# A change to a kernel

A Trainium2 kernel in raw Bass. Each change is traced through the code before it is run; then its result is given, and at the end why.

## The inputs

From the reference program:

~~~python
D_MODEL = 1024
BATCH = 1
SEQ = 512
DEPTH = 2
HEAD_DIM = 64
NSA_HEADS = 8
NSA_KV_GROUPS = 2
NSA_WIDTH = NSA_HEADS * HEAD_DIM
ROPE_DIM = HEAD_DIM // 4
ROPE_THETA = 500000.0
CMP_LEN = 32
CMP_STRIDE = 16
CMP_HIDDEN = 128
SLC_LEN = 64
SLC_TOP = 16
WINDOW = 512
Q_BLOCK = 64
FORCE_SCORE = 1.0e4
NEG_INF = -1.0e30
SGU_WIDTH = 256
SGU_GROUPS = 4
SGU_CHUNK = 128
S5_WIDTH = 256
S5_GROUP_CH = 16
S5_GROUPS = S5_WIDTH // S5_GROUP_CH
S5_STATE = 64
MOE_GROUPS = 4
MOE_EXPERTS_PER_GROUP = 8
MOE_EXPERTS = MOE_GROUPS * MOE_EXPERTS_PER_GROUP
MOE_TOPK = 2
EXPERT_HIDDEN = 512
MOE_BLOCK = 128
RMS_EPS = 1e-6
KV_WIDTH = NSA_KV_GROUPS * HEAD_DIM
IN_PROJ_WIDTH = NSA_WIDTH + 6 * KV_WIDTH + 3 * NSA_HEADS + 2 * SGU_WIDTH + S5_WIDTH + 3 * D_MODEL
kernel_name = "hybrid_nsa_sgu_s5_hiermoe"
~~~

The reference program's inputs, by name, type and shape:

~~~text
x: float32 [1, 512, 1024]
positions: int32 [1, 512]
norm_mix_g: float32 [2, 1024]
w_in: float32 [2, 1024, 5144]
cmp_pos_k: float32 [2, 32, 64]
cmp_pos_v: float32 [2, 32, 64]
cmp_k_w1: float32 [2, 2048, 128]
cmp_k_w2: float32 [2, 128, 64]
cmp_v_w1: float32 [2, 2048, 128]
cmp_v_w2: float32 [2, 128, 64]
w_attn_o: float32 [2, 512, 1024]
sgu_norm_g: float32 [2, 256]
sgu_w: float32 [2, 4, 128, 128]
sgu_b: float32 [2, 4, 128]
w_sgu_o: float32 [2, 256, 1024]
s5_a_re: float32 [2, 16, 64]
s5_a_im: float32 [2, 16, 64]
s5_log_step: float32 [2, 16]
s5_b_re: float32 [2, 16, 64, 16]
s5_b_im: float32 [2, 16, 64, 16]
s5_c_re: float32 [2, 16, 16, 64]
s5_c_im: float32 [2, 16, 16, 64]
s5_d: float32 [2, 256]
s5_glu_w: float32 [2, 256, 256]
s5_glu_b: float32 [2, 256]
w_s5_o: float32 [2, 256, 1024]
w_mix_o: float32 [2, 1024, 1024]
norm_ffn_g: float32 [2, 1024]
router_group_w: float32 [2, 1024, 4]
router_group_b: float32 [2, 4]
router_expert_w: float32 [2, 1024, 32]
router_expert_b: float32 [2, 32]
expert_w_gate: float32 [2, 32, 1024, 512]
expert_w_up: float32 [2, 32, 1024, 512]
expert_w_down: float32 [2, 32, 512, 1024]
norm_final_g: float32 [1024]
~~~

## The kernel

This version passes the check below. Parts that the changes do not touch are left out, as marked.

~~~python
from contextlib import ExitStack
import numpy as np
import concourse.bass as bass
from concourse import mybir
F32 = mybir.dt.float32
I32 = mybir.dt.int32
F32R = mybir.dt.float32r
ALU = mybir.AluOpType
ACT = mybir.ActivationFunctionType
AX = mybir.AxisListType.X
P = 128
D = 1024
S = 512
L = 2
NT = S // P
ND = D // P
H, G, R, DH = 8, 2, 4, 64
NCMP = 31
HALF_ROPE = 8
N_EXP, N_GRP, E_PER = 32, 4, 8
HID = 512
NH = HID // P
CAP = 64
SG = 4
NCH = 8
EPS = 1e-6
NEG = -1.0e30
MAGIC = 12582912.0
TWO_PI = 2.0 * np.pi
# ... lines 30 to 32 left out
PI_SAFE = 3.1415925
SMALL = dict(gmix=(0, 8), gffn=(8, 8), a_re=(16, 8), a_im=(24, 8), lstep=(32, 8), d=(40, 2), glub=(42, 2),
             sgub=(44, 4), w2v=(48, 64), w2k=(112, 128), posk=(240, 32), posv=(272, 32), wnsa=(304, 192))
N_SMALL = 496
C_IDENT, C_ROT, C_CAUSAL, C_CADD, C_C01, C_FREQ = 0, 128, 256, 384, 512, 640
N_CONST = 641
M_TRI, M_ONES, M_IOTA, M_DESC32, M_BASE, M_DESC4 = 0, 128, 256, 320, 352, 384
N_MCONST = 388
O_X = 0
O_XN = 4096
O_HT = 8192
O_SLAB = 12288
O_GATE = 24576
O_KS = 36864
O_KW = 37888
O_KC = 38912
O_V = 41984
O_Z = 43104
O_OACC = 45152
O_YST = 47200
O_XS = 48224
O_S5 = 49248
N_BRANCH = 3072
O_CONST = 50272
O_ROPE = O_CONST + N_CONST
O_SMALL = O_ROPE + 1024
O_BBT = O_SMALL + N_SMALL
O_STAT = O_BBT + 512
N_STAT = 192
O_END = O_STAT + N_STAT
assert O_YST + N_BRANCH == O_CONST and O_END <= 53215
SLAB = 4096
N_SLAB = 15
S_GATE, S_ATT, S_SGU, S_MIX = 5, 11, 12, 13
J_HT, J_SGU, J_S5, J_KC, J_KS, J_Q, J_V, J_GATE, J_MIX, J_H2 = 0, 8, 12, 14, 16, 18, 22, 26, 50, 58
J_END = 66
TAIL = [("mix", 0, 1), ("mix", 1, 1), ("h", 0, 0), ("h", 0, 1), ("mix", 2, 1), ("h", 1, 0), ("h", 1, 1), ("mix", 3, 1),
        ("h", 2, 0), ("h", 2, 1), ("h", 3, 0), ("h", 3, 1)]
J_TAIL = J_MIX + NT
assert J_TAIL + len(TAIL) == J_END
N_ATT = 2 * NT * H
CRED = 2
def build(nc, io):
    ctx = ExitStack()
    with ctx:
        def sem(name):
            return ctx.enter_context(nc.semaphore(name))
        arena = ctx.enter_context(nc.sbuf_tensor("arena", [P, O_END - N_BRANCH], F32))
        with nc.sbuf_tensor("branch", [P, N_BRANCH], F32) as branch:
            pass
        split = ctx.enter_context(nc.sbuf_tensor("split_rows", [P, N_BRANCH], F32R))
        ps = ctx.enter_context(nc.psum_tensor("ps", [P, 8, 512], F32))
        def view(off, *dims):
            n = int(np.prod(dims))
            if O_YST <= off < O_CONST:
                a = branch[:, off - O_YST:off - O_YST + n]
            elif off >= O_CONST:
                a = arena[:, off - N_BRANCH:off - N_BRANCH + n]
            else:
                a = arena[:, off:off + n]
            if len(dims) == 1:
# ... lines 94 to 116 left out
        O_CW = O_KC + 2048
# ... lines 118 to 172 left out
        A = O_KS
# ... lines 174 to 192 left out
        before = view(A, NT, 32); A += 128
# ... lines 194 to 219 left out
        def gf(n):
            return small["gffn"].unsqueeze(2).to_broadcast([P, ND, n])
        def build_pair(i):
            return nc.vector.tensor_tensor(sel.rearrange("p t (b c) -> p t b c", b=2),
                                           iota.unsqueeze(1).unsqueeze(1).to_broadcast([P, NT, 2, CAP]),
                                           slot[:, bass.ds(2 * i, 2), :].rearrange("p e t -> p t e").unsqueeze(3)
                                           .to_broadcast([P, NT, 2, CAP]), ALU.is_equal)
        BANK_BACK = [5, 7]
        BANK_P, BANK_S, BANK_T, BANK_O = [0, 1], [2, 3], [4, 5], [6, 7]
# ... lines 229 to 233 left out
            def _(sp):
                sp.dma_start(x, io["x"].rearrange("b (t p) d -> p (b t) d", p=P)).then_inc(s["pro_in"], 16)
                sp.dma_start(cst, io["consts"]).then_inc(s["pro_in"], 16)
                sp.dma_start(pos_i, io["positions"].to_broadcast([P, S])).then_inc(s["pro_in"], 16)
            @block.vector
            def _(dve):
                dve.wait_ge(s["pro_in"], 48)
                n = 0
                def link(ins):
                    nonlocal n
                    ins.then_inc(s["pro_dve"], 1)
                    n += 1
                    dve.wait_ge(s["pro_dve"], n)
                link(nc.vector.tensor_copy(rr, pos_i))
                link(nc.vector.tensor_scalar(ang, rr, freq, None, ALU.mult))
                reduce_angle(nc, link, ang, kk, rr, r2)
            @block.scalar
            def _(act):
                act.wait_ge(s["pro_dve"], 2 + N_REDUCE)
                nc.scalar.activation(rope_sin, rr, ACT.Sin).then_inc(s["pro_act"], 1)
                nc.scalar.activation(rope_cos, r2, ACT.Sin).then_inc(s["pro_act"], 1)
                act.wait_ge(s["pro_act"], 2)
        names = ("small_in", "bparam_in", "sgu_in", "cglu_in", "router_in", "mconst_in", "slab_in0", "slab_in1", "slab_in2",
                 "chain_dve", "chain_act", "chain_pool", "sumsq_ready", "var_ready", "sd_ready", "xn_ready",
                 "step_ready", "lam_ready", "mag_ready", "angle_ready", "sincos_ready",
                 "planes_clear", "bb_ready", "bb_done", "bb_evac", "proj_done", "proj_free",
                 "vsq_ready", "vvar_ready", "vsd_ready", "vn_ready", "sgu_w_ready", "mixed_done", "mixed_evac", "ysT_done", "ysT_evac",
                 "bu_done", "twist_read", "h_ready", "y_done", "rot_done", "rope_done", "y1_ready", "gelu_done",
                 "glu_done", "glu_read", "s5_done", "hidden_done", "hid_ready", "ckv_done", "ckv_ready", "cs_done", "cs_read",
                 "cexp_in", "cexp_done", "cp_ready", "ct_done", "ct_evac", "oc_done", "oc_evac",
                 "scores_done", "max_done", "exp_done", "tr_done", "pt_evac", "pv_done", "o_evac",
                 "oT_done", "oT_evac", "outp_done", "merge_done", "nsa_tanh", "nsa_ready",
                 "rt_done", "rt_read", "gexp_in", "gexp_done", "e2_in", "e2_done", "sel_ready", "rank_done", "route_done",
                 "x_gathered", "sel_built", "xe_ready", "gu_done", "silu_done", "hid_done", "hT_done", "hT_read",
                 "down_done", "y_read", "y_lo_ready", "pair_zero", "selw_ready", "slot_weight", "table_in", "selT_done", "selT_read", "back_done", "back_added",
                 "we0g", "we0u", "we0d", "we1g", "we1u", "we1d")
        s.update({n: sem(n) for n in names})
        slab_in = [s["slab_in0"], s["slab_in1"], s["slab_in2"]]
        w_in_sem = [[s["we0g"], s["we0u"], s["we0d"]], [s["we1g"], s["we1u"], s["we1d"]]]
        over_names = ("ov_shift", "ov_weights", "ov_sel", "ov_gathered", "ov_xe", "ov_gu", "ov_selw", "ov_selT",
                      "ov_silu", "ov_hid", "ov_hT", "ov_hT_read", "ov_selT_read", "ov_down", "ov_y", "ov_back", "ov_added")
        so = {n: sem(n) for n in over_names}
        over_sems = list(so.values())
        layer_sems = [s[n] for n in names]
        with nc.Fori(0, L) as layer:
            def row(ap):
                return ap[bass.ds(layer, 1)].rearrange("l p n -> (l p) n")
            def expert_rows(ap, e, k):
                return ap[bass.ds(layer, 1), bass.ds(e, 1)].rearrange("l e (k p) n -> p (l e k) n", p=P, k=k)
            with nc.Block() as block:
                @block.sync
                def _(sp):
                    sp.dma_start(view(O_SMALL, N_SMALL), row(io["small"])).then_inc(s["small_in"], 16)
                    sp.dma_start(view(O_YST, 512), row(io["bparam"])).then_inc(s["bparam_in"], 16)
                    sp.dma_start(view(O_GATE + 10240, 768), row(io["sgup"])).then_inc(s["sgu_in"], 16)
                    free = {3: (s["proj_done"], J_S5), 4: (s["proj_done"], J_KS), 5: (s["proj_done"], J_KS + 4),
                            6: (s["proj_done"], J_GATE), 7: (s["hidden_done"], 2), 14: (s["outp_done"], ND)}
                    for k in range(8, 14):
                        free[k] = (s["proj_done"], J_GATE + 4 * (k - 8) + 4)
                    for k in range(N_SLAB):
                        if k in free:
                            sp.wait_ge(*free[k])
                        if k == 4:
                            sp.wait_ge(s["ysT_done"], 2)
                            sp.dma_start(view(O_OACC, 1024), row(io["cglu"])).then_inc(s["cglu_in"], 16)
                        src = io["dense"][bass.ds(layer, 1), k].rearrange("l p n -> (l p) n")
                        sp.dma_start(view(slab[k % 3], SLAB), src).then_inc(slab_in[k % 3], 16)
                    sp.wait_ge(s["merge_done"], ND)
                    load_expert(nc, sp, io, expert_rows, 0, 0, w_gate, w_up, w_down, w_in_sem)
                    sp.wait_ge(s["outp_done"], ND)
                    sp.dma_start(view(O_KS + N_MCONST, 324), row(io["router"])).then_inc(s["router_in"], 16)
                    sp.dma_start(mc, io["mconsts"]).then_inc(s["mconst_in"], 16)
                    sp.wait_ge(s["proj_done"], J_END - 4)
                    load_expert(nc, sp, io, expert_rows, 1, 1, w_gate, w_up, w_down, w_in_sem)
                    with sp.Fori(0, N_EXP // 2 - 1) as i:
                        for b in range(2):
                            e = 2 * i + 2 + b
                            sp.wait_ge(s["gu_done"], 2 * i + b + 1 + CRED)
                            sp.dma_start(w_gate[b], expert_rows(io["expert_w_gate"], e, ND)).then_inc(w_in_sem[b][0], 16)
                            sp.dma_start(w_up[b], expert_rows(io["expert_w_up"], e, ND)).then_inc(w_in_sem[b][1], 16)
                            sp.wait_ge(s["down_done"], 2 * i + b + 1 + CRED)
                            sp.dma_start(w_down[b], expert_rows(io["expert_w_down"], e, NH)).then_inc(w_in_sem[b][2], 16)
                @block.tensor
                def _(pe):
                    def wait_slab(k):
                        pe.wait_ge(slab_in[k % 3], 16 * (k // 3 + 1))
                    def bank_p(n):
                        if n >= 2:
                            pe.wait_ge(s["proj_free"], n - 1)
                        return ps[:, BANK_P[n % 2], :]
                    def feature_job(n, w, col):
                        out = bank_p(n)
                        for k in range(ND):
                            last = nc.tensor.matmul(out, w[:, k, col:col + P], hT[:, k, :], start=(k == 0), stop=(k == ND - 1))
                        last.then_inc(s["proj_done"], 1)
                    def token_job(n, w, lo, hi, t):
                        out = bank_p(n)
                        for k in range(ND):
                            last = nc.tensor.matmul(out[:, 0:hi - lo], hT[:, k, t * P:(t + 1) * P], w[:, k, lo:hi],
                                                    start=(k == 0), stop=(k == ND - 1))
                        last.then_inc(s["proj_done"], 1)
                    def value_job(t):
                        out = bank_p(J_V + t)
                        for k in range(ND):
                            nc.tensor.matmul(out[:, 0:256], hT[:, k, t * P:(t + 1) * P], W[0][:, k, 256:S], start=(k == 0), stop=(k == ND - 1))
                        for k in range(ND):
                            last = nc.tensor.matmul(out[:, 256:280], hT[:, k, t * P:(t + 1) * P], wnsa[:, k, :],
                                                    start=(k == 0), stop=(k == ND - 1))
                        last.then_inc(s["proj_done"], 1)
                    def transpose_x(n, t, half):
                        out = bank_p(n)
                        for d in range(4):
                            f = (4 * half + d) * P
                            last = nc.tensor.transpose(out[:, d * P:(d + 1) * P], xn[:, t, f:f + P], ident)
                        last.then_inc(s["proj_done"], 1)
                    W = [view(slab[k % 3], ND, S) for k in range(3)]
                    for t in range(NT):
                        pe.wait_ge(s["xn_ready"], t + 1)
                        for half in range(2):
                            transpose_x(J_HT + 2 * t + half, t, half)
                    pe.wait_ge(s["proj_free"], ND)
                    wait_slab(0)
                    for t in range(NT):
                        token_job(J_SGU + t, W[0], 0, S, t)
                    pe.wait_ge(s["bb_ready"], 1)
                    for J in range(2):
                        for ri in range(2):
                            last = nc.tensor.transpose(ps[:, BANK_T[0], (2 * J + ri) * P:(2 * J + ri + 1) * P],
                                                       bbar[:, ri, 4 * J:4 * J + 4, :].rearrange("p a b -> p (a b)"), ident)
                    last.then_inc(s["bb_done"], 1)
                    wait_slab(1)
                    for c in range(2):
                        feature_job(J_S5 + c, W[1], c * P)
                    pe.wait_ge(s["vn_ready"], NT)
                    pe.wait_ge(s["sgu_w_ready"], 1)
                    for g in range(SG):
                        last = nc.tensor.matmul(ps[:, BANK_S[g // 2], (g % 2) * 256:(g % 2 + 1) * 256], sgu_w[:, g, :],
                                                vn[:, :, g * 64:(g + 1) * 64], start=True, stop=True)
                        last.then_inc(s["mixed_done"], 1)
                    for c in range(2):
                        feature_job(J_KC + c, W[1], 256 + c * P)
                    pe.wait_ge(s["mixed_evac"], SG)
                    pe.wait_ge(s["bb_evac"], 1)
                    for c in range(2):
                        for t in range(NT):
                            last = nc.tensor.transpose(ps[:, BANK_T[c], t * P:(t + 1) * P], ys[:, t, c * P:(c + 1) * P], ident)
                        last.then_inc(s["ysT_done"], 1)
                    def s5_input(j):
                        J, r = j // 4, 32 * (j % 4)
                        if j == 0:
                            pe.wait_ge(s["proj_free"], J_S5 + 2)
                        else:
                            pe.wait_ge(s["twist_read"], j)
                        for ri in range(2):
                            last = nc.tensor.matmul(ps[:, BANK_S[ri], :], bbT[r:r + 32, J, ri, :], xsT[r:r + 32, J, :],
                                                    start=True, stop=True, tile_position=(r, 0))
                        last.then_inc(s["bu_done"], 1)
                    def s5_output(j):
                        J, r = j // 4, 32 * (j % 4)
                        if j == 0:
                            pe.wait_ge(s["cglu_in"], 16)
                        pe.wait_ge(s["h_ready"], j + 1)
                        for ri in range(2):
                            last = nc.tensor.matmul(ps[r:r + 32, BANK_O[J], :], cc[:, ri, j, :], s5_ab[j % 2][ri],
                                                    start=(ri == 0), stop=(ri == 1), tile_position=(0, r))
                        last.then_inc(s["y_done"], 1)
                    def rotate(n):
                        pe.wait_ge(s["proj_free"], J_KS + n + 1)
                        if n < 2:
                            pe.wait_ge(s["ysT_evac"], 2)
                        else:
                            pe.wait_ge(s["rope_done"], n - 1)
                        raw = q_rot[:, n, :] if n < 2 else q_plain[:, n - 2, :]
                        nc.tensor.matmul(ps[:, BANK_T[n % 2], :], rot, raw, start=True, stop=True).then_inc(s["rot_done"], 1)
                    def hidden(i):
                        wait_slab(4)
                        w = view(slab[1] + 2048 * i, 16, P)
                        pe.wait_ge(s["rope_done"], 5 + i)
                        for l in range(0, 32, 2):
                            last = nc.tensor.matmul(ps[:, BANK_T[i], 0:93].rearrange("p (a b) -> p a b", a=3), w[:, l // 2, :],
                                                    c_in[i][:, :, l:l + 16 * 30 + 1:16], start=(l == 0), stop=(l == 30))
                        last.then_inc(s["hidden_done"], 1)
                    units = {0: [0], 1: [1], 2: [2], 3: [3], 4: [4], 5: [5]}
                    for u in range(10):
                        if u < NCH:
                            s5_input(u)
                        if u < 6:
                            if u in (0, 4):
                                wait_slab(2 + u // 4)
                            feature_job(J_KS + u, W[2 if u < 4 else 0], (u % 4) * P)
                        elif u == 6:
                            for t in range(2):
                                value_job(t)
                        elif u == 7:
                            for t in range(2, NT):
                                value_job(t)
                        elif u == 8:
                            pe.wait_ge(s["planes_clear"], 4)
                            hidden(0)
                        else:
                            hidden(1)
                        if 1 <= u <= 6:
                            rotate(u - 1)
                        if 1 <= u <= NCH:
                            s5_output(u - 1)
                    filled = [0]
                    def fill(m):
                        for _ in range(m):
                            if filled[0] >= 24 * ND:
                                return
                            n, k = divmod(filled[0], ND)
                            if k == 0:
                                if n % 4 == 0:
                                    wait_slab(S_GATE + n // 4)
                                fill.out = bank_p(J_GATE + n)
                            w = view(slab[(S_GATE + n // 4) % 3], ND, S)
                            last = nc.tensor.matmul(fill.out, w[:, k, (n % 4) * P:(n % 4 + 1) * P], hT[:, k, :],
                                                    start=(k == 0), stop=(k == ND - 1))
                            if k == ND - 1:
                                last.then_inc(s["proj_done"], 1)
                            filled[0] += 1
                    fill(4)
                    pe.wait_ge(s["gelu_done"], 2)
                    for m in range(2):
                        for k in range(2):
                            last = nc.tensor.matmul(ps[:, BANK_S[m], :], glu_w[:, k, m * P:(m + 1) * P], xsT[:, k, :],
                                                    start=(k == 0), stop=(k == 1))
                        last.then_inc(s["glu_done"], 1)
                    pe.wait_ge(s["hid_ready"], 2)
                    nc.tensor.matmul(ps[:, BANK_T[0], 0:64], small["w2k"], k_hid.rearrange("p a b -> p (a b)"),
                                     start=True, stop=True)
                    for g in range(G):
                        last = nc.tensor.matmul(ps[:, BANK_T[1], g * 64:(g + 1) * 64],
                                                v_hid[:, g].rearrange("p a b -> p (a b)"), small["w2v"],
                                                start=True, stop=True)
                    last.then_inc(s["ckv_done"], 1)
                    fill(8)
                    pe.wait_ge(s["ckv_ready"], 1)
                    pe.wait_ge(s["glu_read"], 2)
                    for t in range(NT):
                        for h in range(H):
                            col = (t % 2) * 256 + h * 32
                            last = nc.tensor.matmul(ps[:, BANK_S[t // 2], col:col + 32], q_plain[:, h % 4, t * P:(t + 1) * P],
                                                    k_cmp[:, h // 4, :], start=True, stop=True)
                    last.then_inc(s["cs_done"], 1)
                    fill(12)
                    pe.wait_ge(s["cp_ready"], 1)
                    for b in range(2):
                        for i in range(4):
                            t, g = 2 * b + i // 2, i % 2
                            last = nc.tensor.transpose(ps[:, BANK_T[b], i * P:(i + 1) * P],
                                                       c_sc[:, t, g * R:(g + 1) * R, :].rearrange("p a b -> p (a b)"), ident)
                        last.then_inc(s["ct_done"], 1)
                    fill(3)
                    for t in range(NT):
                        pe.wait_ge(s["ct_evac"], t // 2 + 1)
                        if t >= 2:
                            pe.wait_ge(s["oc_evac"], t - 1)
                        for g in range(G):
                            i = (t % 2) * 2 + g
                            last = nc.tensor.matmul(ps[:, BANK_O[t % 2], g * 256:(g + 1) * 256],
                                                    probT[t // 2][:, i * P:(i + 1) * P], v_cmp[:, g, :], start=True, stop=True)
                        last.then_inc(s["oc_done"], 1)
                    pe.wait_ge(s["rope_done"], 6)
                    pe.wait_ge(s["oc_evac"], NT)
                    def step_of(i):
                        return i // 32, (i // 8) % NT, i % 8
                    def scores(i):
                        br, t, h = step_of(i)
                        n = (t + 1) * P
                        if i >= 2:
                            pe.wait_ge(s["exp_done"], i - 1)
                        keys = (k_sel, k_win)[br]
                        out = ps[:, BANK_S[i % 2], 0:n]
                        nc.tensor.matmul(out, q_rot[:, h % 4, t * P:(t + 1) * P], keys[:, h // 4, 0:n], start=True, stop=False)
                        nc.tensor.matmul(out[:, t * P:n], ident, causal, start=False, stop=True).then_inc(s["scores_done"], 1)
                    def transposes(i):
                        t = step_of(i)[1]
                        pe.wait_ge(s["exp_done"], i + 1)
                        if i >= 2:
                            pe.wait_ge(s["pt_evac"], i - 1)
                        for b in range(t + 1):
                            last = nc.tensor.transpose(ps[:, BANK_T[i % 2], b * P:(b + 1) * P], prob[i % 2][:, b * P:(b + 1) * P], ident)
                        last.then_inc(s["tr_done"], 1)
                    def values(i):
                        br, t, h = step_of(i)
                        k = i // 8
                        pe.wait_ge(s["pt_evac"], i + 1)
                        if h == 0 and k >= 2:
                            pe.wait_ge(s["o_evac"], k - 1)
                        c0 = br * P + (h // 4) * DH
                        for b in range(t + 1):
                            last = nc.tensor.matmul(ps[:, BANK_O[k % 2], h * DH:(h + 1) * DH], probT[i % 2][:, b * P:(b + 1) * P],
                                                    v_tok[:, b, c0:c0 + DH], start=(b == 0), stop=(b == t))
                        last.then_inc(s["pv_done"], 1)
                    for i in range(N_ATT + 2):
                        if i < N_ATT:
                            scores(i)
                        fill(3)
                        if 1 <= i <= N_ATT:
                            transposes(i - 1)
                        if i >= 2:
                            values(i - 2)
                    fill(24 * ND)
                    pe.wait_ge(s["o_evac"], 8)
                    pe.wait_ge(s["pt_evac"], N_ATT)
                    for c in range(4):
                        if c >= 2:
                            pe.wait_ge(s["oT_evac"], c - 1)
                        for t in range(NT):
                            last = nc.tensor.transpose(ps[:, BANK_T[c % 2], t * P:(t + 1) * P], oacc[:, t, c * P:(c + 1) * P], ident)
                        last.then_inc(s["oT_done"], 1)
                    wait_slab(S_ATT)
                    wait_slab(S_SGU)
                    pe.wait_ge(s["oT_evac"], 4)
                    pe.wait_ge(s["exp_done"], N_ATT)
                    pe.wait_ge(s["s5_done"], 2)
                    wa = view(slab[S_ATT % 3], 4, D)
                    wb = view(slab[S_SGU % 3], 4, D)
                    for n in range(ND):
                        if n >= 2:
                            pe.wait_ge(s["merge_done"], n - 1)
                        for bank, w, k0, src, nk in ((BANK_S, wa, 0, oT, 4), (BANK_T, wb, 0, ysT, 2), (BANK_O, wb, 2, s5T, 2)):
                            for k in range(nk):
                                last = nc.tensor.matmul(ps[:, bank[n % 2], :], w[:, k0 + k, n * P:(n + 1) * P], src[:, k, :],
                                                        start=(k == 0), stop=(k == nk - 1))
                        last.then_inc(s["outp_done"], 1)
                    pe.wait_ge(s["merge_done"], ND)
                    wait_slab(S_MIX)
                    for t in range(NT):
                        token_job(J_MIX + t, view(slab[S_MIX % 3], ND, S), 0, S, t)
                    wait_slab(S_MIX + 1)
                    for n, (kind, t, half) in enumerate(TAIL):
                        if kind == "mix":
                            token_job(J_TAIL + n, view(slab[(S_MIX + 1) % 3], ND, S), 0, S, t)
                        else:
                            pe.wait_ge(s["xn_ready"], NT + t + 1)
                            transpose_x(J_TAIL + n, t, half)
# ... lines 572 to 593 left out
                    def rows_ready(i):
                        pe.wait_ge(s["selT_read"], i + CRED)
                        pe.wait_ge(s["y_read"], 4 * i + CRED)
                        pe.wait_ge(s["y_lo_ready"], 4 * i + CRED)
                    def row_back(i, n):
                        pe.wait_ge(s["back_added"], 8 * i + n - 1 + 8)
                        to = selT[:, (n // 2) * P:(n // 2 + 1) * P]
                        out = ps[:, BANK_BACK[n % 2], :]
                        cols = slice((n % 2) * 512, (n % 2 + 1) * 512)
                        nc.tensor.matmul(out, to, y_hi[:, cols], start=True, stop=False)
                        nc.tensor.matmul(out, to, y_lo[:, cols], start=False, stop=True).then_inc(s["back_done"], 1)
                    def gather_pair():
                        for d in range(ND):
                            for t in range(NT):
                                last = nc.tensor.matmul(ps[:, 2 + d // 4, (d % 4) * P:(d % 4 + 1) * P],
                                                        xn[:, t, d * P:(d + 1) * P], sel[:, t, :], start=(t == 0), stop=(t == NT - 1))
                        last.then_inc(s["x_gathered"], 1)
                    gather_pair()
                    with pe.Fori(0, N_EXP // 4) as j:
                        for q in range(2):
                            i = 2 * j + q
                            for b in range(2):
# ... lines 616 to 628 left out
                                if b == 0:
# ... lines 630 to 634 left out
                                    last.then_inc(s["selT_done"], 1)
                                else:
                                    pe.wait_ge(s["sel_built"], i + 2)
                                    gather_pair()
# ... lines 639 to 649 left out
                def _(act):
                    n = [0]
                    def link(ins):
                        ins.then_inc(s["chain_act"], 1)
                        n[0] += 1
                        act.wait_ge(s["chain_act"], n[0])
                    def evac(job, ops):
                        act.wait_ge(s["proj_done"], job + 1)
                        for k, (out, src, func, kw) in enumerate(ops):
                            ins = nc.scalar.activation(out, src, func, **kw)
                            if k < len(ops) - 1:
                                link(ins)
                        ins.then_inc(s["proj_free"], 1)
                    def bank(job):
                        return ps[:, BANK_P[job % 2], :]
                    def sum_squares(t):
                        nc.scalar.activation(xn[:, t, :], x[:, t, :], ACT.Square, accum_out=sumsq[:, t:t + 1]).then_inc(s["sumsq_ready"], 1)
                    def root(t, n):
                        act.wait_ge(s["var_ready"], n)
                        nc.scalar.activation(rstd[:, t:t + 1], sumsq[:, t:t + 1], ACT.Sqrt).then_inc(s["sd_ready"], 1)
# ... lines 670 to 695 left out
                    for c in range(2):
                        b = bank(J_KC + c)
                        evac(J_KC + c, [(c_in[c][0:64, 0, :], b[0:64], ACT.Identity, {}), (c_in[c][64:P, 1, 0:S - 1], b[64:P, 1:S], ACT.Identity, {}),
                                        (c_in[c][64:P, 0, 0:S - 1], b[0:64, 1:S], ACT.Identity, {}), (c_in[c][0:64, 1, :], b[64:P], ACT.Identity, {})])
                    for i in range(2):
                        evac(J_KS + i, [(q_rot[:, i, :], bank(J_KS + i), ACT.Identity, {})])
                    for i in range(4):
                        evac(J_Q + i, [(q_plain[:, i, :], bank(J_Q + i), ACT.Identity, dict(scale=DH ** -0.5))])
# ... lines 704 to 724 left out
                    def gate(upto):
                        while got[0] < min(upto, 24):
                            j = J_GATE + got[0]
                            evac(j, [(gates[:, got[0], :], bank(j), ACT.Tanh, dict(scale=0.5))])
                            got[0] += 1
# ... lines 730 to 734 left out
                    for i in range(N_ATT):
# ... lines 736 to 738 left out
                        if i >= 2:
                            act.wait_ge(s["tr_done"], i - 1)
                        else:
                            act.wait_ge(s["ct_done"], 2)
                        nc.scalar.activation(prob[i % 2][:, 0:nk], ps[:, BANK_S[i % 2], 0:nk], ACT.Exp, bias=rowmax[:, i % 4:i % 4 + 1],
# ... lines 744 to 781 left out
                def _(dve):
                    n = [0]
                    v = nc.vector
                    def link(ins):
                        ins.then_inc(s["chain_dve"], 1)
                        n[0] += 1
                        dve.wait_ge(s["chain_dve"], n[0])
                    told = {}
                    def tell(ins, name):
                        ins.then_inc(s[name], 1)
                        told[name] = told.get(name, 0) + 1
                        dve.wait_ge(s[name], told[name])
                    def normalise(k, t):
                        dve.wait_ge(s["sumsq_ready"], NT * k + t + 1)
                        one = slice(t, t + 1)
                        tell(v.tensor_scalar(sumsq[:, one], sumsq[:, one], 1.0 / D, EPS, ALU.mult, ALU.add), "var_ready")
                        dve.wait_ge(s["sd_ready"], NT * k + t + 1)
                        link(v.reciprocal(rstd[:, one], rstd[:, one]))
                        tell(v.tensor_scalar(xn[:, t, :], x[:, t, :], rstd[:, one], None, ALU.mult), "xn_ready")
                    def take_transposed(n, t, half, g):
                        dve.wait_ge(s["proj_done"], n + 1)
                        v.tensor_tensor(hT[:, 4 * half:4 * half + 4, t * P:(t + 1) * P],
                                        ps[:, BANK_P[n % 2], :].rearrange("p (d c) -> p d c", d=4),
                                        g[:, 4 * half:4 * half + 4].unsqueeze(2).to_broadcast([P, 4, P]),
                                        ALU.mult).then_inc(s["proj_free"], 1)
                    _, theta, lam, den, nr, cre, cim, u1, u2, abr, abi = s5_small[:11]
                    def s5_angles():
                        reduce_angle(nc, link, theta, sincos[1], sincos[2], sincos[3])
                        tell(v.tensor_scalar(glub_h, small["glub"], 0.5, None, ALU.mult), "angle_ready")
# ... lines 811 to 915 left out
                    def rope(i):
                        dve.wait_ge(s["rot_done"], i + 1)
                        part = ps[:, BANK_T[i % 2], :]
                        c, d = s5_c, s5_d
                        raw = q_rot[:, i, :] if i < 2 else q_plain[:, i - 2, :]
                        link(v.tensor_tensor(c, part, rope_sin, ALU.mult))
                        link(v.tensor_tensor(d, raw, rope_cos, ALU.mult))
                        if i < 2:
# ... lines 924 to 926 left out
                            tell(v.tensor_tensor(planes[64:P, 1, :], c[64:P], d[64:P], ALU.add), "rope_done")
                        else:
                            tell(v.tensor_tensor(q_rot[:, i - 2, :], c, d, ALU.add), "rope_done")
                    for u in range(NCH):
# ... lines 931 to 980 left out
                    def out_of(k):
                        br, t = divmod(k, NT)
                        dve.wait_ge(s["pv_done"], 8 * k + 8)
                        link(v.reciprocal(rinv, rowsum[:, 8 * k:8 * k + 8]))
                        link(v.tensor_tensor(wgt, rinv, nsa_g[:, t, 1 + br:24:3], ALU.mult))
                        link(v.tensor_tensor(o_tmp.rearrange("p (h d) -> p h d", h=H),
                                             ps[:, BANK_O[k % 2], :].rearrange("p (h d) -> p h d", h=H),
                                             wgt.unsqueeze(2).to_broadcast([P, H, DH]), ALU.mult))
                        tell(v.tensor_tensor(oacc[:, t, :], oacc[:, t, :], o_tmp, ALU.add), "o_evac")
# ... lines 990 to 1015 left out
                    def add_mix(job, t, half):
                        dve.wait_ge(s["proj_done"], job + 1)
                        xs = x[:, t, half * 512:(half + 1) * 512]
                        v.scalar_tensor_tensor(xs, ps[:, BANK_P[job % 2], :], 0.5, xs, ALU.mult, ALU.add).then_inc(s["proj_free"], 1)
                    for t in range(NT):
                        add_mix(J_MIX + t, t, 0)
                    for m, (kind, t, half) in enumerate(TAIL):
                        if kind == "mix":
                            add_mix(J_TAIL + m, t, half)
                            if t == 0:
                                dve.wait_ge(s["proj_free"], J_TAIL + 1)
                                normalise(1, 0)
                        else:
                            take_transposed(J_TAIL + m, t, half, small["gffn"])
                            if half == 1 and t + 1 < NT:
# ... lines 1031 to 1041 left out
                    def one_hot(out, val, top, desc, w, tmp):
                        link(v.tensor_reduce(top, val, AX, ALU.max))
                        link(v.tensor_tensor(out, val, top.unsqueeze(2).to_broadcast([P, NT, w]), ALU.is_equal))
                        link(v.tensor_tensor(out, out, desc.unsqueeze(1).to_broadcast([P, NT, w]), ALU.mult))
                        link(v.tensor_reduce(tmp, out, AX, ALU.max))
                        link(v.tensor_tensor(out, out, tmp.unsqueeze(2).to_broadcast([P, NT, w]), ALU.is_equal))
# ... lines 1048 to 1076 left out
                    for t in range(1, NT):
                        to = before[:, t + 1] if t < NT - 1 else countf[:, 0:N_EXP]
                        link(v.tensor_tensor(to, before[:, t], tot[:, t], ALU.add))
                    link(v.scalar_tensor_tensor(eq, ps[:, BANK_T[0], 0:P].rearrange("p (a b) -> p a b", a=NT), 1.0, before,
# ... lines 1081 to 1089 left out
                    def round_rest(i, b):
                        for half in range(2):
                            dve.wait_ge(s["y_read"], 4 * i + 2 * b + half + 1 + CRED)
                            rows, cols = slice(64 * b, 64 * b + 64), slice(half * 512, (half + 1) * 512)
                            v.scalar_tensor_tensor(y_lo[rows, cols], ps[64 * half:64 * half + 64, 6, :], w_slot[rows],
                                                   y_hi[rows, cols], ALU.mult, ALU.subtract).then_inc(s["y_lo_ready"], 1)
                    def add_back(i, n):
                        dve.wait_ge(s["back_done"], 8 * i + n + 1)
                        dve.wait_ge(s["back_added"], 8 * i + n + 1)
                        xs = x[:, n // 2, (n % 2) * 512:(n % 2 + 1) * 512]
                        v.tensor_tensor(xs, xs, ps[:, BANK_BACK[n % 2], :], ALU.add).then_inc(s["back_added"], 1)
                    def take_pair(i, q):
                        dve.wait_ge(s["x_gathered"], i + 1)
                        v.tensor_tensor(xe[q], ps[:, 2:4, :].rearrange("p k (d c) -> p (k d) c", c=2 * CAP), gf(2 * CAP),
                                        ALU.mult).then_inc(s["xe_ready"], 1)
                    build_pair(0).then_inc(s["sel_built"], 1)
                    take_pair(0, 0)
                    with dve.Fori(0, N_EXP // 4) as j:
                        for q in range(2):
                            i = 2 * j + q
                            for b in range(2):
# ... lines 1111 to 1126 left out
                                if b == 0:
# ... lines 1128 to 1133 left out
                                    dve.sem_inc(s["selT_read"], 1)
                                else:
                                    take_pair(i + 1, 1 - q)
                                round_rest(i, b)
# ... lines 1138 to 1141 left out
                def _(pool):
                    g = nc.gpsimd
                    n = [0]
                    def link(ins):
                        ins.then_inc(s["chain_pool"], 1)
                        n[0] += 1
                        pool.wait_ge(s["chain_pool"], n[0])
                    cleared = [0]
                    def clear_told(ins):
                        ins.then_inc(s["planes_clear"], 1)
                        cleared[0] += 1
                        pool.wait_ge(s["planes_clear"], cleared[0])
                    pool.wait_ge(s["small_in"], 16)
                    for i in range(2):
                        link(g.memset(c_in[i][:, 2, :], 0.0))
                        clear_told(g.tensor_copy(c_in[i][:, 2, 0:32], small["posk" if i == 0 else "posv"]))
                    for planes in (k_sel, k_win):
                        link(g.memset(planes[64:P, 0, :], 0.0))
# ... lines 1160 to 1174 left out
                        def _(dve):
                            nc.vector.tensor_scalar(slot, slot, float(CAP), None, ALU.subtract).then_inc(so["ov_shift"], 1)
                            nc.vector.tensor_scalar(countf, countf, float(CAP), None, ALU.subtract).then_inc(so["ov_shift"], 1)
                            dve.wait_ge(so["ov_shift"], 2)
                            nc.vector.tensor_scalar(counts, countf, 0.0, None, ALU.max).then_inc(so["ov_shift"], 1)
                            dve.wait_ge(so["ov_shift"], 3)
# ... lines 1181 to 1186 left out
                                def _(sp):
                                    for w, name, k in ((w_gate, "expert_w_gate", ND), (w_up, "expert_w_up", ND),
                                                       (w_down, "expert_w_down", NH)):
                                        sp.dma_start(w[0], expert_rows(io[name], e, k)).then_inc(so["ov_weights"], 16)
                                    sp.wait_ge(so["ov_weights"], 48)
# ... lines 1192 to 1250 left out
                                def _(pool):
                                    pool.wait_ge(so["ov_sel"], 1)
                                    nc.gpsimd.tensor_tensor(ov_sel[1], ov_sel[0],
                                                            wtab[:, bass.ds(e, 1), :].rearrange("p e t -> p (e t)").unsqueeze(2)
                                                            .to_broadcast([P, NT, CAP]), ALU.mult).then_inc(so["ov_selw"], 1)
# ... lines 1256 to 1264 left out
            def _(sp):
                sp.dma_start(gfin, io["gfin"].to_broadcast([P, D])).then_inc(fin["f_in"], 16)
                for t in range(NT):
                    sp.wait_ge(fin["f_done"], t + 1)
                    sp.dma_start(io["out"][0, t * P:(t + 1) * P, :], xn[:, t, :]).then_inc(fin["f_out"], 16)
                sp.wait_ge(fin["f_out"], 16 * NT)
            @block.scalar
            def _(act):
                for t in range(NT):
                    nc.scalar.activation(xn[:, t, :], x[:, t, :], ACT.Square, accum_out=sumsq[:, t:t + 1]).then_inc(fin["f_sq"], 1)
                act.wait_ge(fin["f_var"], 1)
                nc.scalar.activation(rstd, sumsq, ACT.Sqrt).then_inc(fin["f_sd"], 1)
            @block.vector
            def _(dve):
                dve.wait_ge(fin["f_sq"], NT)
                nc.vector.tensor_scalar(sumsq, sumsq, 1.0 / D, EPS, ALU.mult, ALU.add).then_inc(fin["f_var"], 1)
                dve.wait_ge(fin["f_sd"], 1)
                nc.vector.reciprocal(rstd, rstd).then_inc(fin["f_chain"], 1)
                dve.wait_ge(fin["f_chain"], 1)
                dve.wait_ge(fin["f_in"], 16)
                for t in range(NT):
                    nc.vector.scalar_tensor_tensor(xn[:, t, :], x[:, t, :], rstd[:, t:t + 1], gfin, ALU.mult, ALU.mult)\
                      .then_inc(fin["f_done"], 1)
N_REDUCE = 8
def reduce_angle(nc, link, ang, kk, rr, r2):
    v = nc.vector
    link(v.tensor_scalar(kk, ang, 1.0 / TWO_PI, MAGIC, ALU.mult, ALU.add))
    link(v.tensor_scalar(kk, kk, MAGIC, None, ALU.subtract))
    link(v.scalar_tensor_tensor(rr, kk, -PI_1, ang, ALU.mult, ALU.add))
    link(v.scalar_tensor_tensor(rr, kk, -PI_2, rr, ALU.mult, ALU.add))
    link(v.scalar_tensor_tensor(rr, kk, -PI_3, rr, ALU.mult, ALU.add))
    link(v.tensor_scalar(rr, rr, PI_SAFE, -PI_SAFE, ALU.min, ALU.max))
    link(v.scalar_tensor_tensor(r2, rr, -1.0, rr, ALU.mult, ALU.max))
    link(v.tensor_scalar(r2, r2, -1.0, float(np.pi / 2), ALU.mult, ALU.add))
def load_expert(nc, sp, io, expert_rows, e, b, w_gate, w_up, w_down, w_sem):
    sp.dma_start(w_gate[b], expert_rows(io["expert_w_gate"], e, ND)).then_inc(w_sem[b][0], 16)
    sp.dma_start(w_up[b], expert_rows(io["expert_w_up"], e, ND)).then_inc(w_sem[b][1], 16)
    sp.dma_start(w_down[b], expert_rows(io["expert_w_down"], e, NH)).then_inc(w_sem[b][2], 16)
def expert_gather(nc, ps, bank, xn, sel):
    for d in range(ND):
        for t in range(NT):
            last = nc.tensor.matmul(ps[:, bank, d * CAP:(d + 1) * CAP], xn[:, t, d * P:(d + 1) * P], sel[:, t, :],
                                    start=(t == 0), stop=(t == NT - 1))
    return last
def expert_gate_up(nc, ps, bank, x_k, wg_k, wu_k, k):
    nc.tensor.matmul(ps[0:64, bank, :], x_k, wg_k, start=(k == 0), stop=(k == ND - 1), tile_position=(0, 0))
    return nc.tensor.matmul(ps[64:P, bank, :], x_k, wu_k, start=(k == 0), stop=(k == ND - 1), tile_position=(0, 64))
def expert_transpose(nc, ps, hid, ident):
    for c in range(NH):
        last = nc.tensor.matmul(ps[:, 4, c * CAP:(c + 1) * CAP], hid[:, c * P:(c + 1) * P], ident[:, 0:CAP], start=True, stop=True)
    return last
def expert_down(nc, ps, bank, hT, wd):
    for k in range(NH):
        for half in range(2):
            last = nc.tensor.matmul(ps[64 * half:64 * half + 64, bank, :], hT[:, k, :], wd[:, k, half * 512:(half + 1) * 512],
                                    start=(k == 0), stop=(k == NH - 1), tile_position=(0, 64 * half))
    return last
def clear(nc, sems):
    nc.all_engine_barrier()
    for x in sems:
        nc.sync.sem_clear(x)
    nc.all_engine_barrier()
def _blocks(a):
    l = a.shape[0]
    return a.reshape((l, 8, 2, 64) + a.shape[3:]).transpose((0, 2, 3, 1) + tuple(range(4, a.ndim + 1))).reshape((l, P, 8) + a.shape[3:])
def _pair_diagonal(a):
    out = np.zeros(a.shape[:3] + (2, 16), a.dtype)
    out[:, 0:64, :, 0] = a[:, 0:64]
    out[:, 64:128, :, 1] = a[:, 64:128]
    return out.reshape(a.shape[:3] + (32,))
def _chunks(a):
    l, r, n = a.shape
    return a.reshape(l, r // P, P, n).transpose(0, 2, 1, 3)
def _flat(*parts):
    return np.ascontiguousarray(np.concatenate([p.reshape(p.shape[0], P, -1) for p in parts], axis=2))
# ... lines 1340 to 1372 left out
    def two(x):
        return x.reshape(L, 16, 2 * DH, P).transpose(0, 2, 1, 3)
# ... lines 1375 to 1381 left out
    def cols(x, n):
        return x.reshape(L, n, P).transpose(0, 2, 1)
    def pos_rows(x):
        y = np.zeros((L, 2, DH, 32), x.dtype)
        y[:, 0] = x.transpose(0, 2, 1)
        y[:, 1, :, 0:31] = x[:, 1:].transpose(0, 2, 1)
        return y.reshape(L, P, 32)
# ... lines 1389 to 1404 left out
def kernel(**inputs):
    import concourse.bacc as _bacc
    from concourse.bass_utils import run_bass_kernel_spmd as _run
    nc = _bacc.Bacc("TRN2", target_bir_lowering=False, num_devices=1)
    arrays = {f"in_{k}": np.ascontiguousarray(v) for k, v in _layout(inputs).items()}
    io = {k[3:]: nc.dram_tensor(k, v.shape, mybir.dt.from_np(v.dtype), kind="ExternalInput").ap() for k, v in arrays.items()}
    io["out"] = nc.dram_tensor("out_0", (1, S, D), F32, kind="ExternalOutput").ap()
    build(nc, io)
    r = _run(nc, [arrays], core_ids=[0])
    return r.results[0]["out_0"]
~~~

## The check

Each version is built for the chip and then run in the instruction-level simulator with its race detector on. The run must end, and the outputs must be finite and agree with the reference within bounds. A version can fail by a data race, a semaphore race, a deadlock, NaN or inf, wrong values, a read of memory that it has not written, or a refusal by the build. The simulator fills memory that was never written with NaN and refuses most reads of bytes that still belong to an earlier tile. The race detector takes semaphore waits and drains, with what follows from them, as order. Queue order serves between TensorE's matmuls and transposes, except in the row-tile case below; on another engine it does not order a compute instruction's write after an earlier compute instruction's read, whatever the distance. It also counts as data races, when nothing orders them, two engines on one PSUM bank and 32-partition quadrant, reads included; two matmuls from different row tiles of one tiling mode into one bank and quadrant; and two Pool instructions in which different Q7 cores both read or both write the same 16 partitions, the cores being counted from each operand's start partition. A wait on an engine's compute instruction covers its earlier compute instructions. Most reads of SBUF or PSUM bytes last written under another tensor's name are refused, padding included.

## Change 1, to the kernel above

~~~diff
--- before.py
+++ after.py
@@ -364,14 +364,16 @@
                     wait_slab(1)
                     for c in range(2):
                         feature_job(J_S5 + c, W[1], c * P)
+                    for c in range(2):
+                        feature_job(J_KC + c, W[1], 256 + c * P)
+                    wait_slab(2)
+                    feature_job(J_KS, W[2], 0)
                     pe.wait_ge(s["vn_ready"], NT)
                     pe.wait_ge(s["sgu_w_ready"], 1)
                     for g in range(SG):
                         last = nc.tensor.matmul(ps[:, BANK_S[g // 2], (g % 2) * 256:(g % 2 + 1) * 256], sgu_w[:, g, :],
                                                 vn[:, :, g * 64:(g + 1) * 64], start=True, stop=True)
                         last.then_inc(s["mixed_done"], 1)
-                    for c in range(2):
-                        feature_job(J_KC + c, W[1], 256 + c * P)
                     pe.wait_ge(s["mixed_evac"], SG)
                     pe.wait_ge(s["bb_evac"], 1)
                     for c in range(2):
@@ -413,13 +415,12 @@
                             last = nc.tensor.matmul(ps[:, BANK_T[i], 0:93].rearrange("p (a b) -> p a b", a=3), w[:, l // 2, :],
                                                     c_in[i][:, :, l:l + 16 * 30 + 1:16], start=(l == 0), stop=(l == 30))
                         last.then_inc(s["hidden_done"], 1)
-                    units = {0: [0], 1: [1], 2: [2], 3: [3], 4: [4], 5: [5]}
                     for u in range(10):
                         if u < NCH:
                             s5_input(u)
-                        if u < 6:
-                            if u in (0, 4):
-                                wait_slab(2 + u // 4)
+                        if 1 <= u < 6:
+                            if u == 4:
+                                wait_slab(3)
                             feature_job(J_KS + u, W[2 if u < 4 else 0], (u % 4) * P)
                         elif u == 6:
                             for t in range(2):
@@ -430,7 +431,7 @@
                         elif u == 8:
                             pe.wait_ge(s["planes_clear"], 4)
                             hidden(0)
-                        else:
+                        elif u == 9:
                             hidden(1)
                         if 1 <= u <= 6:
                             rotate(u - 1)
~~~

### Trace

1. Hunks, in order.
   - Hunk 1 (tensor queue): jobs `J_KC + c` (14, 15) move ahead of the `vn_ready` and `sgu_w_ready` waits. `wait_slab(2)` and `feature_job(J_KS, W[2], 0)` (job 16) join them. These touch PSUM banks 0 and 1, `proj_done`, `proj_free`, slabs 1 and 2, and `slab_in[2]`.
   - Hunk 2: the unused `units` goes, the projection branch becomes `1 <= u < 6`, and `wait_slab(3)` stays at `u == 4`.
   - Hunk 3: `else` becomes `elif u == 9`.

2. Job numbering. The old order is 12, 13, mixed, 14, 15, ysT, then 16 at u=0. The new order is 12, 13, 14, 15, 16, mixed, ysT, then 17 at u=1. Jobs remain consecutive, so each `proj_done` value still names the same job. At u=1, 2 and 3 the columns are 128, 256 and 384 of `W[2]`. At u=4 and 5 they are columns 0 and 128 of `W[0]`. Values at u=6 and 7 give jobs 22 to 25, as `J_V` requires.

3. Does u=0 now fall into `hidden(1)`? With the old `else` it would have. `elif u == 9` stops that, so u=0 runs only `s5_input(0)`. Trips 8 and 9 still run one `hidden` each, giving `hidden_done` 2.

4. Slab waits. `wait_slab(2)` is `slab_in[2] >= 16`. The sync queue issues k=0, 1 and 2 with no entry in `free`, so nothing the tensor queue does later is needed. `wait_slab(3)` at u=4 is `slab_in[0] >= 32`, unchanged.

5. Can a slab be overwritten early?
   - k=3 goes to slab 0 after `proj_done >= 12`, when SGU jobs 8 to 11 are complete.
   - k=4 goes to slab 1 after `proj_done >= 16` and `ysT_done >= 2`. Job 15, the last reader of `W[1]`, is counted in that 16.
   - k=5 goes to slab 2 after 20, so jobs 16 to 19 have finished.
   Moving job 16 leaves all three exact.

6. PSUM banks. `bank_p(14)` waits for `proj_free` 13, `bank_p(15)` for 14 and `bank_p(16)` for 15. Job 16 therefore writes bank 0 only after job 14 is evacuated. Job 17 at u=1 waits for 16. Mixed uses banks 2 and 3, and ysT uses 4 and 5; no new tensor write enters them earlier. The Trainium skill's PSUM page makes bank and quadrant the unit of collision, and these counts keep bank 0 and bank 1 handovers ordered.

7. Can `bank_p(16)` deadlock? It newly requires the first `J_KC` evacuation before any mixed matmul. That evacuation waits for `proj_done >= 15`, which job 14 supplies without mixed. It sits on the scalar queue behind the left-out lines 670 to 695. If a wait on `mixed_done` or `ysT_done` stands there, the cycle closes. No printed scalar line has such a wait, so a cycle is not shown.

8. Waits passed over by the moved jobs: `vn_ready`, `sgu_w_ready`, and for job 16 also `mixed_evac` and `bb_evac`. The moved matmuls read only `hT`, slab 1 and slab 2. `hT` is complete under `proj_free >= ND`, waited before the SGU jobs, and slab 1 under `wait_slab(1)`. Their inputs need none of the skipped waits.

9. What of the evacuated outputs? Scalar writes `c_in` after jobs 14 and 15, and `q_rot[:, 0, :]` after job 16. Formerly job 16's completion implied that mixed had been evacuated and `ys` transposed. Now that write can come before them. Is `q_rot` laid over SGU input or `ys`? The placements of `q_rot`, `vn`, `z` and `ys` are in left-out lines. `sgup` lands at `O_GATE + 10240`, the gate area. The sync wait on `ysT_done` before loading `O_OACC` hints that the earlier contents there matter, but does not place `q_rot`. No overlap can be established from the printed lines.

10. Later consumers. `rotate(0)` at u=1 waits for `proj_free >= 17`, which covers the evacuation of job 16, and for `ysT_evac >= 2` for its bank. `s5_input(0)` still waits for `proj_free >= 16 - 2 = 14`. The rope and S5 counts keep their values.

11. Weighing. The printed counts, slabs and banks all hold. The riskiest new access is the scalar write of `q_rot[:, 0, :]`, whose old order after `mixed_evac` is gone; next is job 16's dependence on the `J_KC` evacuation. Placement and the scalar prefix are unseen, so a race or a deadlock remains possible but undemonstrated. For bank reuse the closing line is `pe.wait_ge(s["proj_free"], n - 1)`. The forecast is a pass with moderate confidence.

Verdict before the run: it passes the check (chance of passing: 56 in 100).

### Result

The version passed the check.

## Why change 1 passed

A near version deadlocked:

~~~text
DeadlockException: Deadlock detected!
simulate(): machine quiescent with 67 timeline(s) still parked — deadlock:
  core 0 I-2412: parked on SemWait { wait: SyncWait { sync_type: semaphore, id: 128, ant_name: Some("proj_done"), wait_mode: sem_ge_imm, wait_value: Some(18), wait_reg: None }, receive_overhead_ns: 8 }
  core 0 I-3149: parked on SemWait { wait: SyncWait { sync_type: semaphore, id: 139, ant_name: Some("bu_done"), wait_mode: sem_ge_imm, wait_value: Some(2), wait_reg: None }, receive_overhead_ns: 7 }
[cut]
~~~

From that version to this one:

~~~diff
--- before.py
+++ after.py
@@ -432,5 +432,5 @@
                             pe.wait_ge(s["planes_clear"], 4)
                             hidden(0)
-                        else:
+                        elif u == 9:
                             hidden(1)
                         if 1 <= u <= 6:
~~~

Taking trip u=0 out of `if 1 <= u < 6:` leaves that trip to fall through the rest of the chain. `elif u == 9:` keeps it out: u=0 then runs only `s5_input(0)`, and `hidden(1)` runs once, at u=9.

The near version kept `else:`, so u=0 entered `hidden(1)`. Its `pe.wait_ge(s["rope_done"], 5 + i)` is `rope_done` >= 6 with i=1. The sixth `rope_done` needs `rotate(5)`, which the same tensor queue issues at u=6, and even `rotate(0)` comes only at u=1. The queue therefore waits for its own later work.

The message fits. At that point `proj_done` is 17 (jobs 0 to 16) and `bu_done` is 1. The parked waits ask for `proj_done` 18, which job 17 at u=1 gives, and `bu_done` 2, which `s5_input(1)` at u=1 gives. The tensor queue's own wait is in the cut part, so `rope_done` is the likely one. `wait_slab(4)` does not hold it: its load needs `proj_done` 16 and `ysT_done` 2, both reached before the loop.

The deciding rule, that a queue cannot pass a wait which only its later instructions satisfy, comes from the code's waits.

On a chip. No chip run of this version is shown, and a pass in the simulator leaves that open.

The trace in hindsight. The forecast was right. Step 3 decided it: it saw that the old `else` would send u=0 into `hidden(1)` and that `elif u == 9` stops that, though it did not follow the resulting wait on `rope_done` to the deadlock. Step 10 misderives one number: "proj_free >= 16 - 2 = 14"; the code is `J_S5 + 2`, 12 + 2 = 14, so the value stands. Step 8's list leaves out one wait that job 16 also moves ahead of, `proj_free` >= 14 in `s5_input(0)`; job 16's own wait for `proj_free` 15 covers it.

Steps 7 and 9 rested on left-out lines: the scalar prefix and the placement of `q_rot`. The pass settles both doubts for the simulator: no cycle closed and no race was reported. Step 11 ranked those doubts as riskiest and did not return to the fall-through that the near version shows, which step 3 had closed for this version.

To carry over. When one trip is taken out of the first branch of an unrolled if/elif chain, check which branch it now falls into, and whether a wait there needs work that the same queue issues only in later trips.
